# A change to a kernel

A Trainium2 kernel in Tile. Each change is traced through the code before it is run; then its result is given, and at the end why.

## The inputs

From the reference program:

~~~python
D_MODEL = 1024
BATCH = 1
SEQ = 512
DEPTH = 2
GRID_W = 64
CTX_LEN = 256
EPS = 1e-6
CONV_DIM = 512
CONV_WIDTH = 31
MLSTM_HEADS = 4
MLSTM_QK = 64
MLSTM_V = 128
MLSTM_CHUNK = 64
AB_SIZES = (CONV_DIM, CONV_DIM, MLSTM_HEADS * MLSTM_QK, MLSTM_HEADS * MLSTM_QK,
            MLSTM_HEADS * MLSTM_V, MLSTM_HEADS * MLSTM_V, 4 * MLSTM_HEADS)
AB_IN = sum(AB_SIZES)
AB_OUT = CONV_DIM + MLSTM_HEADS * MLSTM_V
MLA_HEADS = 16
MLA_Q_LORA = 512
MLA_KV_LORA = 256
MLA_NOPE = 64
MLA_ROPE = 32
MLA_V = 64
MLA_QK = MLA_NOPE + MLA_ROPE
MLA_IN = MLA_Q_LORA + MLA_KV_LORA + MLA_ROPE
ROPE_BASE = 10000.0
ATTN_BLOCK = 128
FFN_DIM = 2816
FFN_CONV_WIDTH = 3
DA_HEADS = 4
DA_HEAD_DIM = 64
DA_V_DIM = 2 * DA_HEAD_DIM
DA_QK = 2 * DA_HEADS * DA_HEAD_DIM
DA_WIDTH = DA_HEADS * DA_V_DIM
DIL_GROUPS = ((128, 1), (512, 4), (2048, 16))
DB_HEADS = 8
DB_HEAD_DIM = 64
DB_WIDTH = DB_HEADS * DB_HEAD_DIM
N_BRANCH = 2
FFN_HIDDEN = -(-8 * D_MODEL // (3 * 256)) * 256
Q_BLOCK = 128
def setup_inputs(seed=0):
    out = dict(first_inputs(seed))
    for name, value in second_inputs(seed + 1).items():
        if name != "x":
            out[name + "_2"] = value
    return out
def setup_inputs(seed=0):
    import zlib
    import numpy as np
    out = dict(_drawn_inputs(seed))
    spreads = {}
    factors = {'ab_ln_b': 4.162,
     'mla_q_norm': 8.0,
     'mla_q_gain': 8.0,
     'mla_k_gain': 8.0,
     'ffn_conv_b': 4.343}
    for name, (base, spread) in spreads.items():
        noise = np.random.default_rng([zlib.crc32(name.encode()), seed]).standard_normal(out[name].shape)
        drawn = base * np.exp(spread * noise) if base else spread * noise
        out[name] = jnp.asarray(drawn.astype(out[name].dtype))
    for name, factor in factors.items():
        out[name] = (out[name] * factor).astype(out[name].dtype)
    return out
~~~

## The kernel

This version passes the check below. Parts that the changes do not touch are left out, as marked.

~~~python
import math
from contextlib import ExitStack, contextmanager
from itertools import chain
import numpy as np
import concourse.bass as bass
import concourse.tile as tile
import concourse.bacc as bacc
from concourse import mybir
from concourse.bass_utils import run_bass_kernel_spmd
F32 = mybir.dt.float32
F32R = mybir.dt.float32r
AF = mybir.ActivationFunctionType
ALU = mybir.AluOpType
AX = mybir.AxisListType
PSUM = bass.MemoryType.PSUM
P = 128
D = 1024
KD = 8
T = 512
TC = 256
TA = T + TC
EPS = 1e-6
# ... lines 23 to 109 left out
def host(inputs):
# ... lines 111 to 161 left out
    for l in range(2):
        for n, up, dn in (("f", "ffn_w_in", "ffn_w_out"), ("s", "w_gate_up_2", "w_down_2")):
# ... lines 164 to 169 left out
            for kt in PARTS:
                out.append(_chunks(wd[k0 * P : (k0 + kt) * P], kt, 256).reshape(-1))
# ... lines 172 to 177 left out
    hp = np.concatenate([np.arange(64), 64 + rp])
    wq = g["mla_w_uq"][0].reshape(512, 16, 96)[:, :, hp].reshape(512, 4, 384)
# ... lines 180 to 183 left out
    for l in range(2):
# ... lines 185 to 188 left out
        qs = []
        for gi in range(3):
            b = 1536 * (gi + 1)
            qs.append(w[:, b : b + 512].reshape(D, 4, P))
            qs.append(w[:, b + 512 : b + 1024].reshape(D, 4, P))
            vs.append(w[:, b + 1024 : b + 1536])
        a[f"d_v{l}"] = _chunks(np.concatenate(vs, 1), 2, 512)
        a[f"l_qk{l}"] = _chunks(np.stack(qs, 2).reshape(D, 3072), 8, P)
        gt = w[:, 6144:].reshape(D, 2, 8, P).transpose(0, 2, 1, 3).reshape(D, 2048)
        a[f"d_gt{l}"] = _chunks(gt, 8, P)
        a[f"d_wab{l}"] = _chunks(np.concatenate([g["w_a_2"][l], g["w_b_2"][l]], 0), 8, P)
        a[f"d_wo{l}"] = _chunks(g["w_out_2"][l], 8, P)
    return a
class Prog:
    def __init__(self, tc, I, dbg=None):
# ... lines 204 to 210 stand in the diff
        return self.par_t[:rows, o + lo : o + (w if hi is None else hi)]
    def con(self, n):
        o, w = _CON[n]
        return self.con_t[:, o : o + w]
    def dump(self, name, aps):
        if self.dbg is None or name not in self.dbg:
            return
        for i, ap in enumerate(aps):
# ... lines 219 to 222 left out
    def small(self, shape, name, dtype=F32):
        self.cnt += 1
        return self.sm.tile(shape, dtype, name=f"{name}_{self.cnt}", tag=name)
    def ps(self, tag="mm"):
        self.cnt += 1
        return self.psp.tile([P, 512], F32, name=f"ps_{tag}_{self.cnt}", tag=tag)
    def tl(self, pool, shape, tag, dtype=F32, bufs=None):
        self.cnt += 1
        return pool.tile(shape, dtype, name=f"{tag}_{self.cnt}", tag=tag, bufs=bufs)
    def raw(self, src, n=WC, pool=None):
# ... lines 233 to 235 left out
    def weights(self, src, n=WC, lo=None):
# ... lines 237 to 239 left out
        self.nc.scalar.copy(h[:, :n], r[:, :n])
        (lo or self.nc.vector).tensor_tensor(l[:, :n], r[:, :n], h[:, :n].bitcast(F32), ALU.subtract)
        return h, l
    def split(self, *a, **k):
        self.split_g(*a, **k)()
    def split_g(self, hi, lo, src, scale=None, bias=None):
        nc = self.nc
        if bias is not None:
            nc.scalar.activation(hi, src, AF.Identity, bias=bias)
            return lambda: nc.vector.scalar_tensor_tensor(lo, src, bias, hi.bitcast(F32), ALU.add, ALU.subtract)
        if scale is not None:
            nc.scalar.activation(hi, src, AF.Copy, scale=scale)
            return lambda: nc.vector.scalar_tensor_tensor(lo, src, scale, hi.bitcast(F32), ALU.mult, ALU.subtract)
        nc.scalar.copy(hi, src)
        return lambda: nc.vector.tensor_tensor(lo, src, hi.bitcast(F32), ALU.subtract)
    def pin(self, ins):
        if self.pinned:
            self.tc.keep_in_program_order(ins)
        return ins
    def by_parts(self, parts, units, cost, make, factor, loop):
        left, each = iter(()), 0
        self.pinned = True
        for a, b in parts:
            t, at = 0, self.LOOP
            for u in units:
                t += cost(a, b) / 2400
                while at + each / 2 < t + 0.4 and next(left, 0) != 0:
                    at += each
                make(u, a, b)
                at = max(at, t + 0.4) + each / 3
            next(left, None)
            R = factor(a, b)
            for _ in left:
                pass
            left, each = loop(R, a, b), (b - a) * 1.13 / 256
        for _ in left:
            pass
        self.pinned = False
    LOOP = 4.0
    def mm3(self, out, a, b, first, last):
        mm = self.nc.tensor.matmul
        mm(out, a[0], b[0], start=first, stop=False)
# ... lines 282 to 290 stand in the diff
            self.run_t += x.shape[-1]
# ... lines 292 to 303 stand in the diff
        n = len(wts)
        for k, (wh, wl, c) in enumerate(wts):
            xh, xl = rhs[k]
            for (w, x, f, s) in (
                (wh, xh, k == 0, False), (wh, xl, False, False), (wl, xh, False, k == n - 1)
            ):
                for o, (lo, hi) in zip(outs, segs):
# ... lines 311 to 314 left out
    def fmk_g(self, src, rhs, segs, tag="mm", every=0):
        wh, wl = self.weights(src)
        return (yield from self.fm_g([(wh, wl, P * k) for k in range(KD)], rhs, segs, P, tag, every))
    @staticmethod
    def whole(g):
        while True:
            try:
                next(g)
            except StopIteration as e:
                return e.value
    def fm(self, *a, **k):
        return self.whole(self.fm_g(*a, **k))
# ... lines 327 to 333 stand in the diff
            for o, lhs in zip(outs, lhss):
                ah, al = lhs[k]
                mm(o[:, :n], ah, wh[:, ws], start=(k == 0), stop=False)
                mm(o[:, :n], ah, wl[:, ws], start=False, stop=False)
                mm(o[:, :n], al, wh[:, ws], start=False, stop=(k == len(wts) - 1))
        return outs
    def rstd(self, blocks, dim, eps, name, more=None):
        nc = self.nc
        n = len(blocks)
        st = self.ps("st")
        for i, b in enumerate(blocks):
# ... lines 345 to 353 left out
    def rstd_of(self, ss, n, dim, eps, name):
        nc = self.nc
        v = self.small([P, n], "rv_" + name)
        self.pin(nc.vector.tensor_scalar(v, ss, 1.0 / dim, eps, ALU.mult, ALU.add))
        r = self.small([P, n], "rs_" + name)
        self.pin(nc.gpsimd.tensor_tensor(r, v, self.nhalf[:, :n], ALU.pow))
        return r
    def over(self, cols, out, mat="I"):
        for i, c in enumerate(cols):
# ... lines 363 to 380 left out
    def factor(self, S, a, b):
        cols = [(i * P, i * P + P) for i in range((b - a) // P)]
        r = self.rstd([S[0][:, a + i : a + j] for i, j in cols], D, EPS, "x2", [S[1][:, i:j] for i, j in cols])
        one = self.last_mm
        R = self.ps("st")
        self.over([r[:, i : i + 1] for i in range(len(cols))], R)
        self.pins, self.run_t = [(self.PIN[0], one), (self.PIN[1], self.last_mm)], 0
# ... lines 388 to 394 left out
        nc.scalar.activation(th, cs, AF.Tanh, scale=0.5)
# ... lines 396 to 400 left out
    def ada_first(self, d, pool, mp):
        nc = self.nc
        ps = self.ps("ad")
# ... lines 404 to 411 left out
        nc.scalar.copy(row, ps[:, :256])
# ... lines 413 to 422 left out
    def ada(self, layer, ch):
        nc = self.nc
        ps = self.ps("ad")
# ... lines 426 to 437 left out
        nc.scalar.copy(row, ps)
# ... lines 439 to 445 left out
            mod[:, 4 * ch : 4 * ch + 4, :], mp[:, :8].rearrange("p (j i) -> p j i", i=2),
            self.par(f"ada_b{layer}", 4 * ch, 4 * ch + 4).unsqueeze(2).to_broadcast([P, 4, 2]), ALU.add,
        )
        if ch in (2, 3, 8, 9):
            nc.vector.tensor_scalar_add(mod[:, 4 * ch : 4 * ch + 4, :], mod[:, 4 * ch : 4 * ch + 4, :], 1.0)
        yield
    def fill(self, us):
# ... lines 453 to 461 stand in the diff
    def side(self, n=1):
        for _ in range(n):
            next(self.side_work, None)
    def m(self, layer, s, d, i):
        return self.mod[layer][:, 8 * s + d, i : i + 1]
    def first(self):
        nc, tc, I = self.nc, self.tc, self.I
        mm = nc.tensor.matmul
        hs = self.h_tiles(TA)
        with tc.tile_pool(name="n0", bufs=2) as tp, tc.tile_pool(name="raw0", bufs=self.RAW0) as rp:
            self.load_x()
            nc.sync.dma_start(self.con_t, I["con"])
            acc = [self.tl(tp, [P, TA], "sqacc") for _ in range(2)]
# ... lines 475 to 482 left out
            R = [self.ps("st") for _ in range(2)]
# ... lines 484 to 488 left out
            lat = [self.ps(t) for t in ("mm", "mm", "ml")]
            ctx = [self.ps("ml") for _ in range(2)]
            outs = [(lat[0], ctx[0][:, :TC]), (lat[1], ctx[1][:, :TC]), (lat[2],), (ctx[0][:, TC:],)]
            def product(k, u, segs):
                wh, wl, m = ws[min(u, 2)]
                w = slice(m * k, m * k + m)
                xh, xl = hs[k]
                for wt, x, f, e in ((wh, xh, k == 0, False), (wh, xl, False, False), (wl, xh, False, k == KD - 1)):
                    for o, (a, b) in zip(outs[u], segs):
                        mm(o[:m, : b - a], wt[:, w], x[:, a:b], start=f, stop=e)
            for k in range(KD):
# ... lines 500 to 502 left out
                for (a, b), i in zip(self.SEG, (0, 1)):
# ... lines 504 to 506 left out
                    self.split(hs[k][0][:, a:b], hs[k][1][:, a:b], t[:, a:b], bias=self.m(0, 0, k, i))
# ... lines 508 to 513 left out
    def turn(self, layer, s, hs, acc, tile):
        return layer, s, hs, [acc, None], tile, TA - acc.shape[1]
# ... lines 516 to 535 left out
    def staged(self, srcs, rhs, ctx=False):
        mm = self.mm
# ... lines 538 to 551 left out
        first = [self.ps() for _ in srcs[:2]]
# ... lines 553 to 559 left out
    def mixer0(self, hs, made):
        nc, tc, I = self.nc, self.tc, self.I
        SEG = self.SEG
        with tc.tile_pool(name="m0a", bufs=1) as mp, tc.tile_pool(name="m0t", bufs=2) as tp:
            def pair():
# ... lines 565 to 576 left out
            def work():
                for j in range(4):
                    accs.append((yield from self.conv_g(mp, j, hs, cw, None if j else made)))
                yield
                for j in range(4):
                    if j == self.NORM:
                        yield from self.conv_norm(mp, accs, mixc)
                    t = pair()
                    o = yield from self.fmk_g(I["ab_fm"][12 + j], hs, SEG, every=2)
                    for q, u in zip(o, t):
                        nc.scalar.activation(u, q[:, : u.shape[1]], AF.Tanh, scale=0.5)
                    th.append(t)
                    yield
# ... lines 590 to 615 left out
            for j in range(4):
                hl = [self.tl(self.hp, [P, TA], "h", F32R) for _ in range(2)]
# ... lines 618 to 652 left out
        for _ in range(n):
# ... lines 654 to 696 left out
    def conv_norm(self, mp, accs, mix):
# ... lines 698 to 707 left out
            l, c = self.ps("st"), self.ps("st")
# ... lines 709 to 711 left out
        st = self.ps("st")
# ... lines 713 to 716 left out
        R = both(mu)
# ... lines 718 to 731 left out
        R = both(self.rstd([q[:, o : o + P] for o in offs], 512, EPS, "c6"))
# ... lines 733 to 737 left out
        for j in range(4):
# ... lines 739 to 746 left out
            hl = [self.tl(mp, [P, TA], tag, F32R, bufs=n) for _ in range(2)]
# ... lines 748 to 750 left out
    def gates0(self, mp, tp, G16):
        nc = self.nc
        pt = self.ps("st")
        for tb in range(6):
            nc.tensor.transpose(pt[:, 16 * tb : 16 * tb + 16], G16[:, tb * P : tb * P + P], self.con("I")[:16, :16])
# ... lines 756 to 765 left out
        nc.scalar.activation(e, e, AF.Exp, scale=-1.0)
# ... lines 767 to 778 left out
        for dst, src in ((LI, lambda tb, d: gt[:, tb, d, 0, :]), (LF, lambda tb, d: f[:, tb, d, :])):
            nc.gpsimd.memset(dst, 0.0)
            for a, b, s0 in ((0, TC, 0), (TC, TA, 2)):
                o = self.ps("st")
                for i in range((b - a) // P):
                    sb = s0 + i
                    nc.tensor.matmul(o[0:4, i * P : i * P + P], src(sb, 0), self.con("I"), start=True, stop=True)
# ... lines 786 to 799 left out
        for xi, src in enumerate((LI, LF, F_)):
            o = self.ps("st")
            for sb in range(6):
                nc.tensor.transpose(o[:, 36 * sb : 36 * sb + 36], src[:, sb * P : sb * P + P], self.con("I")[:36, :36])
            nc.scalar.copy(T3[:, xi].rearrange("p t c -> p (t c)"), o[:, :216])
        o = self.ps("st")
# ... lines 806 to 821 left out
    def mlstm(self, tp, q, k_, v1, gate, th):
# ... lines 823 to 827 left out
                l, c = self.ps("st"), self.ps("st")
# ... lines 829 to 838 left out
        for h in range(4):
# ... lines 840 to 843 left out
            for ib in range(6):
                o = ib * P
                qi = qc[:, o : o + P] if ib < 2 else ql[:, o - TC : o - TC + P]
# ... lines 847 to 881 left out
                if ib == 3 and h < 3:
                    nxt = spread(h + 1)
# ... lines 884 to 901 left out
            def end(h=h, hs=hs, ss=ss):
                rs = self.rstd_of(ss, 6, 128, EPS, "l6")
# ... lines 904 to 906 left out
                for (a, b), t in zip(self.SEG, th[h]):
                    pt = self.ps("st")
                    for i in range((b - a) // P):
                        nc.tensor.transpose(pt[:, i * P : i * P + P], hs[:, a // P + i, :], self.con("I"))
                    nc.vector.scalar_tensor_tensor(t, t, 1.0, pt[:, : b - a], ALU.add, ALU.mult)
        end()
    def conv_ffn(self, layer, hs, ctx, begin, sq, loop=None):
        nc, tc, I = self.nc, self.tc, self.I
        segs = self.SEG if ctx else self.SEG[:1]
        lo = 0 if ctx else TC
        W = TA - lo
        up = I[f"fup{layer}"]
        with tc.tile_pool(name=f"f{layer}", bufs=1) as fp:
# ... lines 920 to 924 left out
            first = self.staged([up[i] for i in range(3)], hs, ctx)
# ... lines 926 to 961 left out
        src = self.I[f"fdn{layer}"][off + m2 * P * n : off + (m2 + 1) * P * n].rearrange("(p c) -> p c", p=P)
        return self.weights(src, n)
    def ffn_pair(self, fp, layer, j, og, ov, segs, lo, W):
# ... lines 965 to 975 left out
        nc.scalar.activation(t, y, AF.Square, scale=math.sqrt(0.044715))
        nc.vector.scalar_tensor_tensor(t, t, 1.0, y, ALU.add, ALU.mult)
        nc.scalar.activation(t, t, AF.Tanh, scale=GELU_C)
# ... lines 979 to 982 left out
        hl = (self.tl(fp, [P, W], "hid", F32R, bufs=16), self.tl(fp, [P, W], "hid", F32R, bufs=16))
        self.split(hl[0], hl[1], t)
        return hl
    def ffn_down(self, layer, hid, w, m2, segs, lo, after=None):
# ... lines 987 to 1001 left out
    def mixer1a(self, mp, hs):
        nc, tc, I = self.nc, self.tc, self.I
        SEG = self.SEG
        if True:
# ... lines 1006 to 1009 left out
            with tc.tile_pool(name="m1t", bufs=2) as tp, self.psums(5, 3):
# ... lines 1011 to 1020 left out
                for o, (a, b) in zip(self.fm([(wh, wl, 32 * k) for k in range(KD)], hs, SEG, m=32), SEG):
                    nc.scalar.copy(kr[:, a:b], o[:32, : b - a])
                pt = self.ps("st")
                for tb in range(6):
                    nc.tensor.transpose(pt[:, 32 * tb : 32 * tb + 32], kr[:, tb * P : tb * P + P], self.con("I")[:32, :32])
                k0 = self.tl(tp, [P, 6, 32], "k0")
                nc.scalar.copy(k0.rearrange("p t c -> p (t c)"), pt[:, :192])
                ksq = self.tl(tp, [P, 6, 32], "ksq")
                nc.vector.tensor_tensor(ksq, k0, k0, ALU.mult)
                nc.vector.tensor_reduce(krs, ksq, AX.X, ALU.add)
                tabs = {}
                for n in ("q", "k"):
                    tb_ = mp.tile([P, 4, 4, 16], F32, name=f"rt_{n}")
                    g = self.par(f"{n}_rope")
                    for i, (cs, lo) in enumerate((("mcos", 0), ("msin", 16), ("msin", 0), ("mcos", 16))):
# ... lines 1036 to 1048 left out
                for k in range(4):
                    (o,) = self.fmk(I["m_cq"][k], hs, SEG[:1])
                    self.split(cq[k][0], cq[k][1], o, scale=self.par("q_norm", k, k + 1))
# ... lines 1052 to 1056 left out
                        nc.gpsimd.tensor_tensor(acc[:, :T], acc[:, :T], s[:, :T], ALU.add)
                rq = self.rstd([acc[:, i * P : i * P + P] for i in range(4)], 512, EPS, "rq")
            self.lat = (cq, ckv, KR, krs, rc, rq, tabs)
    def mixer1b(self, m1, h2):
        nc, tc, I = self.nc, self.tc, self.I
# ... lines 1062 to 1070 stand in the diff
                        yield from q
                        yield from kv
                    else:
                        for n in (2, 1, 1, 1, 1):
                            for _ in range(n):
                                next(kv)
                            next(q, None)
# ... lines 1078 to 1110 stand in the diff
                    lambda: self.tl(tp, [P, 6, 256], "pT", bufs=3)[:, 0],
                )
                def unit(d, a, b):
                    w = ws[d // 4]
                    (o,) = self.fm([(w[0], w[1], 512 * k + P * (d % 4)) for k in range(2)], ohl, [(a - TC, b - TC)])
# ... lines 1116 to 1124 left out
    def mla_kv(self, tp, qd, ckv, rc, KR, krs, Ks, Vs):
        nc = self.nc
        w = self.weights(self.I["m_ukv"][qd])
        for tb in range(6):
            sl = slice(tb * P, tb * P + P)
            (o,) = self.tm([[(c[0][:, sl], c[1][:, sl]) for c in ckv]], [(w[0], w[1], 512 * k) for k in range(2)], 512)
            v = self.tl(tp, [P, 256], "V", bufs=12)
            nc.scalar.activation(v, o[:, 256:512], AF.Copy, scale=rc[:, tb : tb + 1])
            k = self.tl(tp, [P, 4, 96], "K", bufs=11)
# ... lines 1134 to 1138 left out
            ss = self.small([P, 4], "kss")
            nc.vector.tensor_reduce(ss, sq[:, :, 0:64], AX.X, ALU.add)
# ... lines 1141 to 1147 left out
            Ks.append(k)
            Vs.append(v)
            yield
    def mla_q(self, tp, qd, cq, rq, tab, Qs, scs):
        nc = self.nc
        ws = [self.weights(self.I["m_uq"][qd * 2 + i], 768) for i in range(2)]
        for tb in range(4):
            sl = slice(tb * P, tb * P + P)
# ... lines 1156 to 1159 left out
            q = self.tl(tp, [P, 4, 96], "Q", bufs=8)
            nc.scalar.activation(q.rearrange("p h c -> p (h c)"), o[:, :384], AF.Copy, scale=rq[:, tb : tb + 1])
            sq = self.tl(tp, [P, 4, 96], "qsq")
            nc.scalar.activation(sq, q, AF.Square)
            ss = self.small([P, 4], "kss")
            nc.vector.tensor_reduce(ss, sq, AX.X, ALU.add)
            r = self.rstd_of(ss, 4, 96, EPS, "k4")
            sc = self.tl(self.sm, [P, 2, 4], "qsc", bufs=8)
# ... lines 1168 to 1171 left out
            for i, src in enumerate((r1, r2, r1, r2)):
# ... lines 1173 to 1175 left out
            Qs.append(q)
            scs.append(sc)
            yield
    def mla_turn(self, tp, K, Q, h0, out):
        nc = self.nc
        ident = self.con("I")
        for h in (h0, h0 + 1):
            kt = self.tl(tp, [96, TA], "kT", bufs=4)
            for a, n in ((0, 4), (4, 2)):
                pt = self.ps("st")
                for i in range(n):
                    nc.tensor.transpose(pt[:96, i * P : i * P + P], K[a + i][:, h, :], ident)
                dst, src = kt[:, a * P : (a + n) * P], pt[:96, : n * P]
                if a == 0:
                    nc.scalar.activation(dst, src, AF.Copy, scale=self.par("k_gain", rows=96))
                else:
                    nc.vector.tensor_scalar_mul(dst, src, self.par("k_gain", rows=96))
            qt = self.tl(tp, [96, T], "qT", bufs=4)
            pt = self.ps("st")
            for i in range(4):
# ... lines 1196 to 1254 stand in the diff
        return g, xg, tile2, sq
    def pre_x(self, st, k, a, b):
        self.pre_part(st, k, a - TC, b - TC)
    def pre_part(self, st, k, a, b):
        low = self.pre_g(st, k, a, b)
        self.pin(low())
    def pre_g(self, st, k, a, b):
# ... lines 1262 to 1264 left out
        low = self.split_g(xg[k][0][:, a:b], xg[k][1][:, a:b], x, scale=self.par(g, k, k + 1))
# ... lines 1266 to 1287 left out
    def make_R(self, acc):
        r = self.rstd([acc[:, i * P : i * P + P] for i in range(4)], D, EPS, "x4")
        Rp = self.ps("st")
        self.over([r[:, i : i + 1] for i in range(4)], Rp)
        R = self.tl(self.xgp, [P, T], "R", bufs=1)
        self.nc.scalar.copy(R, Rp)
        return R
    def rope(self, ap, ps):
        nc = self.nc
        out = self.tl(ap, [P, T], "qk", bufs=self.QK)
        nc.scalar.copy(out, ps)
# ... lines 1299 to 1307 left out
    def mixer2(self, l, xg, acc, after):
        nc, tc, I = self.nc, self.tc, self.I
        av = acc.rearrange("p (i b) -> p i b", b=4)
        R = self.make_R(acc)
# ... lines 1312 to 1318 left out
        with tc.tile_pool(name=f"ma{l}", bufs=2) as ap:
# ... lines 1320 to 1348 left out
            def gates(d):
                for i in range(2):
                    yield from project(I[f"d_gt{l}"][2 * d + i], gts[d], gate)
            def stack(h):
                self.until(lambda: len(dq[h]) == 2)
# ... lines 1354 to 1356 left out
            for i, (o,) in enumerate(self.staged(srcs[:3], xg)):
                dq[i // 2].append(rope(o))
            def work():
                yield from project(srcs[3], dq[1], rope)
                yield from self.values(ap, l, 0, xg, nat, r, 0, va)
                for i in range(4, 8):
                    yield from project(srcs[i], dq[i // 2], rope)
                yield from self.values(ap, l, 1, xg, win, r, 8, vw)
                yield from self.values(ap, l, 2, xg, cls, r, 4, v1)
                for i in range(24):
                    if i == 8:
                        yield from self.values(ap, l, 3, xg, cls, r, 4, v2)
                    yield from project(I[f"l_qk{l}"][i], lq[i // 6], rope)
                for d in range(3):
                    yield from gates(d)
            def units():
                for h in range(4):
                    for qb in range(4):
                        if (h, qb) == (3, 3):
                            self.until(lambda: len(lq[0]) == 6)
                        yield 1, self.FILL[0], self.diff_unit(ap, h, qb, qk[h], va, lam, of[h], sub)
                        if (h, qb) == (0, 1):
                            qk[1] = stack(1)
                        if qb == 3 and h < 2:
                            qk[h + 2] = stack(h + 2)
                        elif qb == 3:
                            t = four(h % 2)
                            if h == 2:
                                nc.sync.dma_start(t, I["dmask"])
                                qk["dm"] = t
                            else:
                                of.extend(t[:, i] for i in range(4))
                for hp in range(4):
                    pT = []
                    for u in range(8):
                        if u == self.READY:
                            self.until(lambda: hp == 3 or len(lq[hp + 1]) == 6)
                        yield 2, self.FILL[1 + (hp > 0)], self.dil_unit(
                            ap, hp, u // 4, u % 4, lq[hp], (vw, v1, v2), qk["dm"], of[4 + hp], pT
# ... lines 1396 to 1407 stand in the diff
            S = [self.tl(ap, [P, T], "rsw", bufs=3), None]
            def made(o, d, a, b):
                self.add_sq(S, d, o, a, lambda: self.tl(ap, [P, T], "p", bufs=4))
                nc.scalar.copy(ys[d][:, a:b], o)
            for d in range(5):
# ... lines 1413 to 1418 left out
            def unit(d, a, b):
                w = ws[d - 5]
                (o,) = self.fm([(w[0], w[1], P * k) for k in range(KD)], mg, [(a, b)])
# ... lines 1422 to 1427 left out
    def until(self, cond):
        while not cond():
            self.step()
    def merge(self, ap, l, gates, gts, of):
        nc, I = self.nc, self.I
        o2 = []
        for k in range(8):
            tags = ("v", 12) if k < 6 else ("qk", self.QK)
            hl = [self.tl(ap, [P, T], tags[0], F32R, bufs=tags[1]) for _ in range(2)]
            self.split(hl[0], hl[1], of[k])
            o2.append(hl)
        lows = [self.tl(ap, [P, 4, T], "pT", F32R) for _ in range(2)]
        rest = self.tl(ap, [P, 4, T], "of", F32R, bufs=1)
        mg = []
        for d in range(KD):
            wh, wl = self.weights(I[f"d_wab{l}"][d])
            g = gts[d]
            for i in range(2):
                (q,) = self.fm([(wh, wl, P * k) for k in range(4 * i, 4 * i + 4)], o2[4 * i : 4 * i + 4], [(0, T)])
                nc.vector.scalar_tensor_tensor(g[i], g[i], 1.0, q, ALU.add, ALU.mult)
            nc.gpsimd.tensor_tensor(g[0], g[0], g[1], ALU.add)
            hl = [self.tl(ap, [P, T], "od", F32R, bufs=4) if d < 4 else rest[:, d - 4], lows[d // 4][:, d % 4]]
            self.split(hl[0], hl[1], g[0], scale=0.5)
            mg.append(hl)
# ... lines 1452 to 1468 left out
    def values(self, ap, l, vi, xg, blocks, r, r0, out):
        nc = self.nc
        mm = self.mm
        outs = [self.ps() for _ in blocks]
        for c in range(4):
            wh, wl = self.weights(self.I[f"d_v{l}"][4 * vi + c])
            for kk in range(2):
                k = 2 * c + kk
                ws = slice(512 * kk, 512 * kk + 512)
                for o, block in zip(outs, blocks):
# ... lines 1479 to 1484 left out
        for i, o in enumerate(outs):
            v = self.tl(ap, [P, T], "v", bufs=12)
            if i % 2:
                nc.scalar.activation(v, o, AF.Copy, scale=r[:, r0 + i : r0 + i + 1])
            else:
                nc.vector.tensor_scalar_mul(v, o, r[:, r0 + i : r0 + i + 1])
            out.append(v)
        yield
    def stack(self, ap, t, q, k):
        nc = self.nc
        halves = (slice(0, 64), slice(64, 128))
        def swapped(src):
            sw = self.tl(ap, [P, T], "rsw", bufs=3)
            for c, r in enumerate(halves):
# ... lines 1499 to 1502 left out
        for src, to in ((k, kt), (q, qt)):
            sw = swapped(src)
            for c, r in enumerate(halves):
                nc.scalar.copy(to[r, c], src[r])
                o = halves[1 - c]
                if src is k:
                    nc.gpsimd.tensor_copy(to[o, c], sw[o])
                    nc.vector.tensor_tensor(kl[r], k[r], to[r, c].bitcast(F32), ALU.subtract)
                else:
# ... lines 1512 to 1536 stand in the diff
                retire(fill)
# ... lines 1538 to 1543 stand in the diff
        q, k, kl = qk
        sl = slice(qb * P, qb * P + P)
        sm = self.small([P, 2], "dsm")
        ps_, s_ = [], []
        for c in range(2):
            s = self.ps("st")
            s_.append(s)
            r = slice(64 * c, 64 * c + 64)
            pe(mm(s, q[:, c, sl], k[:, c], start=True, stop=False))
            pe(mm(s, q[r, c, sl], kl[r], start=False, stop=True))
            mx = self.small([P, 1], "mx")
            nc.vector.tensor_reduce(mx, s, AX.X, ALU.max)
            nc.vector.tensor_scalar_mul(mx, mx, -0.125)
            p = self.tl(ap, [P, T], "p", bufs=4)
            nc.scalar.activation(p, s, AF.Exp, bias=mx, scale=0.125, accum_out=sm[:, c : c + 1])
            ps_.append(p)
            if c == 0:
                yield
        rs = self.small([P, 2], "drs")
        nc.vector.reciprocal(rs, sm)
        nc.vector.tensor_tensor(rs[:, 1:2], rs[:, 1:2], lam, ALU.mult)
        nc.vector.tensor_scalar_mul(ps_[1], ps_[1], rs[:, 1:2])
        nc.vector.scalar_tensor_tensor(ps_[0], ps_[0], rs[:, 0:1], ps_[1], ALU.mult, ALU.add)
        yield
        if qb == 0:
            self.aT = self.tl(ap, [P, 4, 4, P], "pT")
            self.ss = self.small([P, 4], "dss")
        aT, ss = self.aT, self.ss
        for kb in range(4):
            pe(nc.tensor.transpose(s_[0][:, kb * P : kb * P + P], ps_[0][:, kb * P : kb * P + P], ident))
        nc.scalar.copy(aT[:, qb].rearrange("p k q -> p (k q)"), s_[0])
        yield
        self.until(lambda: len(va) == 4)
        o = s_[1][:, :P]
        for kb in range(4):
            pe(mm(o, aT[:, qb, kb], va[kb][:, h * P : h * P + P], start=(kb == 0), stop=(kb == 3)))
        nc.scalar.copy(of[:, sl], o)
        nc.scalar.activation(ps_[0][:, :P], o, AF.Square, accum_out=ss[:, qb : qb + 1])
        self.spare = s_[0]
        if qb < 3:
# ... lines 1584 to 1588 left out
        pt = self.spare if h < 3 else self.ps("st")
        for i in range(4):
            pe(nc.tensor.transpose(pt[:, i * P : i * P + P], ov[:, i], ident))
        nc.scalar.activation(of, pt, AF.Copy, scale=sub)
    def dil_unit(self, ap, hp, c, b, t, vs, dm, of, pTs):
        nc, pe = self.nc, self.pe
        mm, ident = nc.tensor.matmul, self.con("I")
        r0 = 64 * c
        cv = [a[r0 : r0 + 64].rearrange("p (i b) -> p i b", b=4) for a in t]
        s = self.ps("st")
# ... lines 1599 to 1609 left out
        mx = self.small([P, 1], "mx")
        nc.vector.tensor_tensor_reduce(p, s, dm[:, b], 1.0, -3e38, ALU.add, ALU.max, mx)
        nc.vector.tensor_scalar_mul(mx, mx, -0.125)
        sm = self.small([P, 1], "sm")
        nc.scalar.activation(p, p, AF.Exp, bias=mx, scale=0.125, accum_out=sm)
        rs = self.small([P, 1], "rsm")
# ... lines 1616 to 1626 left out
        o = self.ps("st")
# ... lines 1628 to 1646 left out
    def ffn2(self, l, xg, acc, nxt, after):
        nc, tc, I = self.nc, self.tc, self.I
        R = self.make_R(acc)
        with tc.tile_pool(name=f"sf{l}", bufs=1) as fp, tc.tile_pool(name=f"st{l}", bufs=2) as tp:
# ... lines 1651 to 1653 left out
            def hidden(g, u):
# ... lines 1655 to 1661 left out
                hl = [self.tl(tp, [P, T], "hid", F32R, bufs=16) for _ in range(2)]
# ... lines 1663 to 1684 left out
            first = [o for (o,) in self.staged([I[f"sup{l}"][i] for i in range(3)], xg)]
# ... lines 1686 to 1706 left out
    def psums(self, mm, st, two=0, **more):
        return Psums(self, dict(mm=mm, st=st, two=two, **more))
    def run(self, out, stop=None):
        nc, tc, I = self.nc, self.tc, self.I
        self.NPOOL = 10
        self.stop = stop
        with (
            tc.tile_pool(name="cons", bufs=1) as cp,
            tc.tile_pool(name="small", bufs=4) as self.sm,
            tc.tile_pool(name="w", bufs=3) as self.wp,
        ):
# ... lines 1718 to 1729 left out
            with tc.tile_pool(name="xl", bufs=8) as self.xlp, ExitStack() as late:
# ... lines 1731 to 1752 left out
        src = self.I["xT"]
# ... lines 1754 to 1758 left out
    def block1(self):
        nc, tc, I = self.nc, self.tc, self.I
        def both():
            return [[c, t] for c, t in zip(self.xc, self.xl)]
        with (
            tc.tile_pool(name="xc", bufs=8) as self.xcp, tc.tile_pool(name="ad", bufs=1) as self.adp,
            tc.tile_pool(name="h1", bufs=16) as self.hp,
        ):
# ... lines 1767 to 1778 left out
            m1 = ExitStack()
            self.mixer1a(m1.enter_context(tc.tile_pool(name="m1", bufs=1, side="right")), st[2])
        self.h2 = ExitStack()
# ... lines 1782 to 1784 left out
class Psums:
# ... lines 1786 to 1797 left out
        self.before = getattr(self.prog, "psp", None)
        self.prog.psp = self
# ... lines 1800 to 1803 left out
        self.prog.psp = self.before
    def tile(self, shape, dt, name, tag):
        return self.pools[tag].tile(shape, dt, name=name, tag=tag)
    def two(self):
        self.prog.cnt += 1
        return self.pools["two"].tile([P, 2, 512], F32, name=f"two_{self.prog.cnt}", tag="two")
def kernel(**inputs):
    arrays = host(inputs)
    nc = bacc.Bacc("TRN2", target_bir_lowering=False, num_devices=1)
    ins = {k: nc.dram_tensor("in_" + k, list(v.shape), F32, kind="ExternalInput").ap() for k, v in arrays.items()}
# ... lines 1814 to 1819 left out
~~~

## The check

Each version is built for the chip and then run in the instruction-level simulator with its race detector on. The run must end, and the outputs must be finite and agree with the reference within bounds. A version can fail by a data race, a semaphore race, a deadlock, NaN or inf, wrong values, a read of memory that it has not written, or a refusal by the build. The simulator fills memory that was never written with NaN and refuses most reads of bytes that still belong to an earlier tile. Tile gives a tile its slot at its first write; tiles of one tag take their slots in the order in which the code first writes them, while other ready work may be reordered; a deadlock over slots is found when the kernel is built.

## Change 1, to the kernel above

~~~diff
--- before.py
+++ after.py
@@ -204,7 +204,8 @@
         self.tc, self.nc, self.I = tc, tc.nc, I
         self.dbg = dbg
         self.pins = []
-        self.pinned = self.strict = False
+        self.pinned = False
+        self.marks = []
         self.cnt = self.cols = self.owed = 0
     def par(self, n, lo=0, hi=None, rows=P):
         o, w = _PAR[n]
@@ -282,9 +283,13 @@
         mm(out, a[0], b[1], start=False, stop=False)
         mm(out, a[1], b[0], start=False, stop=last)
     def pe(self, ins):
-        if self.strict:
-            self.tc.keep_in_program_order(ins)
+        self.last_pe = ins
         return ins
+    def mark(self):
+        self.marks.append(self.last_pe)
+        self.pins = [(0, self.marks[-self.LAG])] if len(self.marks) >= self.LAG else []
+        self.run_t = 0
+    LAG = 6
     def mm(self, out, w, x, **k):
         self.cols += x.shape[-1]
         if self.pins:
@@ -292,12 +297,12 @@
             if len(self.pins) > 1 and self.run_t >= self.pins[1][0]:
                 self.pins.pop(0)
             t, ins = self.pins[0]
-            if t + 12000 < self.run_t:
+            if t + 12000 < self.run_t and not self.marks:
                 self.pins = []
             elif t <= self.run_t:
                 with self.tc.issue_after(ins.ins):
                     return self.nc.tensor.matmul(out, w, x, **k)
-        return self.pe(self.nc.tensor.matmul(out, w, x, **k))
+        return self.nc.tensor.matmul(out, w, x, **k)
     def fm_g(self, wts, rhs, segs, m=P, tag="mm", every=0):
         mm = self.mm
         outs = [self.ps(tag) for _ in segs]
@@ -327,7 +332,7 @@
     def fmk(self, *a, **k):
         return self.whole(self.fmk_g(*a, **k))
     def tm(self, lhss, wts, n, tags=("mm",) * 2 + ("ml",) * 3 + ("st",)):
-        mm = self.nc.tensor.matmul
+        mm = self.mm
         outs = [self.ps(t) for _, t in zip(lhss, tags)]
         for k, (wh, wl, c) in enumerate(wts):
             ws = slice(c, c + n)
@@ -453,9 +458,10 @@
         self.owed += 2400 * us
         while self.owed > 0 and self.step():
             pass
+    WAIT = 1
     def step(self):
         c = self.cols
-        if next(self.side_work, 0) == 0:
+        if next(self.side_work, 0) in (0, self.WAIT):
             return False
         self.owed -= self.cols - c
         return True
@@ -1062,9 +1068,11 @@
         cq, ckv, KR, krs, rc, rq, tabs = self.lat
         if True:
             with tc.tile_pool(name="m1b", bufs=2) as tp, self.psums(2, 2, 2):
-                new, first, nxt = {}, [], []
+                new = [([], [], [], []) for _ in range(4)]
+                turned = [([], []) for _ in range(4)]
+                heads = [[] for _ in range(4)]
+                nxt = []
                 def make(qd):
-                    new[qd] = ([], [], [], [])
                     q = self.mla_q(tp, qd, cq, rq, tabs["q"], *new[qd][2:])
                     kv = self.mla_kv(tp, qd, ckv, rc, KR, krs, *new[qd][:2])
                     if qd:
@@ -1078,33 +1086,49 @@
                         nxt.append(make(1))
                         for _ in range(self.EARLY):
                             next(nxt[0])
-                    yield from self.mla_turn(tp, new[qd][0], new[qd][2], 0, first)
-                def out(qd, ohl):
+                    yield from turn(qd, 0)
+                def turn(qd, i):
+                    return self.mla_turn(tp, new[qd][0], new[qd][2], 2 * i, turned[qd][i])
+                def out(qd):
                     for mg in range(2):
                         w = self.weights(I["m_o"][mg * 4 + qd])
                         for di in range(4):
                             d = 4 * mg + di
-                            (o,) = self.fm([(w[0], w[1], 512 * k + P * di) for k in range(2)], ohl, [(0, T)])
+                            (o,) = self.fm([(w[0], w[1], 512 * k + P * di) for k in range(2)], heads[qd], [(0, T)])
                             xs = self.xs(d, TC, TA)
                             nc.vector.scalar_tensor_tensor(xs, o, self.m(1, 2, d, 0), xs, ALU.mult, ALU.add)
                             yield
+                def work():
+                    for qd in range(4):
+                        while self.at < qd:
+                            yield self.WAIT
+                        yield from turn(qd, 1)
+                        if qd < 3:
+                            yield from make(qd + 1) if qd else nxt[0]
+                        if qd:
+                            yield from out(qd - 1)
+                def units():
+                    for qd in range(4):
+                        self.at = qd
+                        for i in range(2):
+                            self.until(lambda: len(turned[qd][i]) == 2)
+                            if (qd, i) == (3, 0):
+                                m1.close()
+                                self.hp = h2.enter_context(tc.tile_pool(name="h2", bufs=16, side="right"))
+                            for g in range(2):
+                                for h in range(2):
+                                    for qi in range(2):
+                                        yield 1, self.FILLM[qd], self.mla_unit(
+                                            tp, new[qd][1], new[qd][3], i, g, h, qi, turned[qd][i][h], heads[qd]
+                                        )
                 for _ in make(0):
                     pass
-                left = iter(())
-                for qd in range(4):
-                    if qd == 3:
-                        m1.close()
-                        self.hp = h2.enter_context(tc.tile_pool(name="h2", bufs=16, side="right"))
-                    K, V, Q, qs = new.pop(qd)
-                    turned, first, second = first, [], []
-                    self.side_work = chain(
-                        self.mla_turn(tp, K, Q, 2, second),
-                        nxt[0] if qd == 0 else make(qd + 1) if qd < 3 else (), left,
-                    )
-                    ohl = [self.mla_pair(tp, V, qs, 2 * i, kq) for i, kq in enumerate((turned, second))]
-                    self.side(99)
-                    if qd < 3:
-                        left = out(qd, ohl)
+                self.side_work = work()
+                self.owed = 0
+                self.attend(units())
+                while self.step():
+                    pass
+                ohl = heads[3]
                 ws = [self.weights(I["m_o"][mg * 4 + 3]) for mg in range(2)]
                 st = self.turn(
                     1, 3, self.h_tiles(T), self.tl(tp, [P, TA], "p", bufs=4)[:, :T],
@@ -1196,59 +1220,63 @@
                 nc.tensor.transpose(pt[:96, i * P : i * P + P], Q[i][:, h, :], ident)
             nc.scalar.activation(qt, pt[:96], AF.Copy, scale=self.par("q_gain", rows=96))
             out.append((kt, qt))
+            self.cols += 20 * P
             yield
-    def mla_pair(self, tp, V, qs, h0, turned):
-        nc = self.nc
+    FILLM = ((0.8, 0.7, 0.5),) * 4
+    def mla_unit(self, tp, V, qs, pair, g, i, qi, turned, out):
+        nc, pe = self.nc, self.pe
         ident = self.con("I")
-        kT, qT = zip(*turned)
-        hl = [self.tl(tp, [P, T], "mo", F32R, bufs=8) for _ in range(2)]
-        for g in range(2):
-            pTs = []
-            for i, h in enumerate((h0, h0 + 1)):
-                pT = self.tl(tp, [P, 6, 256], "pT", bufs=3)
-                pTs.append(pT)
-                for qi in range(2):
-                    qb = 2 * g + qi
-                    s = self.psp.two()
-                    self.side(1 + (not i and not qi))
-                    for c in range(2):
-                        nc.tensor.matmul(
-                            s[:, c, :384], qT[i][:, qb * P : qb * P + P], kT[i][:, c * 384 : c * 384 + 384],
-                            start=True, stop=True,
-                        )
-                    mx = self.small([P, 1], "mx")
-                    nc.vector.tensor_reduce(mx, s[:, :, :384], AX.XY, ALU.max)
-                    nb = self.small([P, 1], "nb")
-                    nc.vector.tensor_tensor(nb, mx, qs[qb][:, 1, h : h + 1], ALU.mult)
-                    p = self.tl(tp, [P, TA], "p", bufs=4)
-                    sm = self.small([P, 1], "sm")
-                    nc.scalar.activation(
-                        p.rearrange("p (c n) -> p c n", c=2), s[:, :, :384], AF.Exp, bias=nb,
-                        scale=qs[qb][:, 0, h : h + 1], accum_out=sm,
-                    )
-                    rs = self.small([P, 1], "rsm")
-                    nc.vector.reciprocal(rs, sm)
-                    nc.vector.tensor_scalar_mul(p, p, rs)
-                    for a, n in ((0, 4), (4, 2)):
-                        pt = self.ps("st")
-                        for j in range(n):
-                            nc.tensor.transpose(pt[:, j * P : j * P + P], p[:, (a + j) * P : (a + j + 1) * P], ident)
-                        dst = pT[:, a : a + n, qi * P : qi * P + P]
-                        src = pt[:, : n * P].rearrange("p (k q) -> p k q", k=n)
-                        if (a == 0) == (qi == 0):
-                            nc.vector.tensor_copy(dst, src)
-                        else:
-                            nc.scalar.copy(dst, src)
-            o = self.ps()[:, :256]
-            for kb in range(6):
-                for i, h in enumerate((h0, h0 + 1)):
-                    nc.tensor.matmul(
-                        o[64 * i : 64 * i + 64], V[kb][:, 64 * h : 64 * h + 64],
-                        pTs[i][:, kb, :], start=(kb == 0), stop=(kb == 5),
-                    )
-            qs_ = slice(g * 256, g * 256 + 256)
-            self.split(hl[0][:, qs_], hl[1][:, qs_], o)
-        return hl
+        kT, qT = turned
+        h = 2 * pair + i
+        qb = 2 * g + qi
+        s = self.psp.two()
+        for c in range(2):
+            pe(nc.tensor.matmul(
+                s[:, c, :384], qT[:, qb * P : qb * P + P], kT[:, c * 384 : c * 384 + 384], start=True, stop=True
+            ))
+        mx = self.small([P, 1], "mx")
+        nc.vector.tensor_reduce(mx, s[:, :, :384], AX.XY, ALU.max)
+        nb = self.small([P, 1], "nb")
+        nc.vector.tensor_tensor(nb, mx, qs[qb][:, 1, h : h + 1], ALU.mult)
+        p = self.tl(tp, [P, TA], "p", bufs=4)
+        sm = self.small([P, 1], "sm")
+        nc.scalar.activation(
+            p.rearrange("p (c n) -> p c n", c=2), s[:, :, :384], AF.Exp, bias=nb, scale=qs[qb][:, 0, h : h + 1],
+            accum_out=sm,
+        )
+        rs = self.small([P, 1], "rsm")
+        nc.vector.reciprocal(rs, sm)
+        nc.vector.tensor_scalar_mul(p, p, rs)
+        yield
+        if qi == 0:
+            if i == 0:
+                self.pTs = []
+            self.pTs.append(self.tl(tp, [P, 6, 256], "pT", bufs=3))
+        pTs = self.pTs
+        for b, (a, n) in enumerate(((0, 4), (4, 2))):
+            pt = s[:, b]
+            for j in range(n):
+                pe(nc.tensor.transpose(pt[:, j * P : j * P + P], p[:, (a + j) * P : (a + j + 1) * P], ident))
+            dst = pTs[i][:, a : a + n, qi * P : qi * P + P]
+            src = pt[:, : n * P].rearrange("p (k q) -> p k q", k=n)
+            if (a == 0) == (qi == 0):
+                nc.vector.tensor_copy(dst, src)
+            else:
+                nc.scalar.copy(dst, src)
+        yield
+        if (i, qi) != (1, 1):
+            return
+        if g == 0:
+            out.append([self.tl(tp, [P, T], "mo", F32R, bufs=8) for _ in range(2)])
+        o = self.ps()[:, :256]
+        for kb in range(6):
+            for c in range(2):
+                pe(nc.tensor.matmul(
+                    o[64 * c : 64 * c + 64], V[kb][:, 128 * pair + 64 * c : 128 * pair + 64 * c + 64],
+                    pTs[c][:, kb, :], start=(kb == 0), stop=(kb == 5),
+                ))
+        qs_ = slice(g * 256, g * 256 + 256)
+        self.split(out[pair][0][:, qs_], out[pair][1][:, qs_], o)
     HALF = ((0, 256), (256, 512))
     def pre(self, g, tile2, sq):
         xg = [[self.tl(self.xgp, [P, TX], "xg", F32R) for _ in range(2)] for _ in range(KD)]
@@ -1396,12 +1424,10 @@
                         )
             self.side_work = work()
             self.owed = 0
-            self.strict = True
             self.fill(self.FILL[3][0])
             qk[0] = stack(0)
             self.fill(self.FILL[3][1])
             self.attend(units())
-            self.strict = False
             self.side(999)
             mg = self.merge(ap, l, gates, gts, of)
             ys = [self.tl(ap, [P, T], "v", bufs=12) for _ in range(KD)]
@@ -1512,25 +1538,28 @@
                     nc.scalar.copy(to[o, c], sw[o])
                     nc.vector.tensor_tensor(to[o, c], sw[o], to[o, c].bitcast(F32), ALU.subtract)
         return qt, kt, kl
-    FILL = ((1.2, 3.7, 1.2, 1.2), (3, 2, 1), (2, 1.2, 0.7), (4, 12))
+    FILL = ((1.2, 3.7, 1.2, 1.2), (3.5, 2.2, 1.2), (2, 1.2, 0.7), (4, 12))
     READY = 5
     def attend(self, units):
         now, late = [], None
+        def stage(u):
+            next(u, 0)
+            self.mark()
         def retire(fill):
             nonlocal late
             u = now.pop(0)
-            next(u, 0)
+            stage(u)
             self.fill(fill[1])
-            next(u, 0)
+            stage(u)
             if late:
-                next(late, 0)
+                stage(late)
             late = u
             self.fill(fill[2])
         for ahead, fill, u in units:
-            next(u)
-            if ahead == 1:
+            stage(u)
+            if len(fill) > 3:
                 self.fill(fill[3])
-                next(u)
+                stage(u)
             now.append(u)
             self.fill(fill[0])
             if len(now) > ahead:
@@ -1538,6 +1567,7 @@
         while now:
             retire(fill)
         next(late, 0)
+        self.marks, self.pins = [], []
     def diff_unit(self, ap, h, qb, qk, va, lam, of, sub):
         nc, pe = self.nc, self.pe
         mm, ident = nc.tensor.matmul, self.con("I")
~~~

### Trace

1. The diff in order.
- `__init__`: `strict` goes, `marks` arrives.
- `pe`/`mark`/`mm`: `pe` only records `last_pe`; `mark` pins later `mm` calls behind the sixth-last mark; `mm` no longer calls `pe`.
- `tm`: matmuls go through `self.mm`, so they add to `self.cols` and take pins.
- `step`: returns False on `WAIT` (1) as well as on exhaustion.
- `mixer1b`: per-quad lists `new`, `turned`, `heads`; side work `work()`, main stream `units()`, driven by `attend`.
- `mla_turn`: adds `20 * P` columns per head.
- `mla_unit` replaces `mla_pair`: score PSUM `two` is reused for the transposes; tags `p`, `pT`, `mo`, `mm`.
- `mixer2`, `FILL`, `attend`: `strict` removed, budgets changed, the extra stage keyed on `len(fill) > 3`, marks cleared at the end.

2. Is `last_pe` set before the first `mark()`? `stage` runs `next(u, 0)` first, and the first stage of `mla_unit` issues `pe(nc.tensor.matmul(...))`. `marks[-self.LAG]` is guarded by a length test. Every pin names an instruction already traced, so `issue_after` edges run forward in program order. No cycle from them alone.

3. Is `len(fill) > 3` the same choice as before for the old callers? `diff_unit` passes `FILL[0]` with four numbers and gets the extra stage; `dil_unit` passes three and does not. `FILLM` rows have three, so `mla_unit` gets three stages: scores and softmax, transposes, product. With `ahead` = 1, unit u+1's scores precede unit u's transposes. Two `two` tiles are live, and the pool has 2. Unit u+2 writes after unit u's transposes are evacuated. That closes.

4. Transposes into `s[:, b]`: s is [P, 2, 512], one bank each; 4 transposes fill 512 columns, 2 fill 256. The scores in it were read by `tensor_reduce` and `activation`, accesses that Tile tracks on the same tile. V columns `128 * pair + 64 * c` equal the old `64 * h` with h = 2·pair + c. Of `pT`'s 3 slots, the pair of one g is read at unit (1,1)'s third stage, before the next g's second tile. Values are kept.

5. Can `until` spin for ever on `WAIT`? `units` sets `self.at = qd` before `until`; `turned[qd][0]` comes from iteration qd-1 and `turned[qd][1]` from iteration qd, both allowed by then. `turned[0][0]` is filled by `for _ in make(0)`. Closed.

6. What does `WAIT` do to the budget? `fill` does `self.owed += 2400 * us` and then `while self.owed > 0 and self.step()`. On `WAIT`, `step` returns False before `self.owed -= ...`. The debt is kept and grows until `at` moves.

7. Numbers for quad 0. There are 2·2·2·2 = 16 units. Unit 0 gives only `fill[0]` = 0.8; units 1 to 15 give 0.8+0.7+0.5 = 2.0 each: 30.8 us, or 73920 columns, before `units` is asked for quad 1. Work available in iteration 0:
- `turn(0, 1)`: 2·2560 = 5120.
- make(1), four `mla_q` blocks: contraction 512 is 4 chunks, 3 products, width 384: 4608 each, 18432.
- six `mla_kv` blocks: 2·3·512 = 3072 each, 18432.
- `turn(1, 0)`: 5120.
Total 47104, less what the `EARLY` steps already did (that constant is not printed; call their columns e ≥ 0). So all of V[1] is traced, and the debt on reaching quad 1 is at least 73920 − 47104 = 26816, plus e.

8. The first moves of quad 1: `self.at = 1`, `turned[1][0]` is ready, `stage(u)` runs unit 16's scores, then `fill(0.8)`: debt 28736 + e. At this point unit 15 of quad 0 has done only its first stage; its transposes and product come in the following `retire`. The burst takes `turn(1, 1)`: 23616 + e left. `make(2)` does q first: 18432, leaving 5184 + e. Then `mla_kv` block 0: 2112 + e. Still positive, so block 1: −960 + e. Then unit 15's second stage, `fill(0.7)` adds 1680, the debt is at least 720, so block 2 as well. Only then does unit 15's third stage trace `o = self.ps()[:, :256]`. A larger e only adds blocks.

9. Can those V blocks get slots? `v = self.tl(tp, [P, 256], "V", bufs=12)`: V[0] holds 6, V[1] holds 6. A V[2] tile needs a V[0] tile released. Every V[0][kb] is still to be read by unit 15's product, `V[kb][:, 128 * pair + 64 * c : ...]` for kb 0 to 5, with pair 1 and g 1. So `nc.scalar.activation(v, o[:, 256:512], ...)` of block 0 waits for unit 15's product.

10. Does that product have its PSUM slot? `tm` with one lhs takes `self.ps("mm")`; unit 15's o is also tag `mm`. `self.psums(2, 2, 2)` gives `mm` two banks (2 + 2 + 2·2 is all 8 that the Trainium skill's PSUM page counts). Tiles of a tag are first written in code order: block 0's o, block 1's o, block 2's o, then unit 15's o. Blocks 0 and 1 hold both slots until their V copies read them, and those copies wait on step 9. Unit 15's o stands behind them. This is a cycle: V copy → V[0] release → unit 15's product → `mm` slot → V copy.

11. Is there a way out by reordering? Other ready work may move, but the order within tag `mm` is fixed and `V` has no thirteenth slot. V[1] is unreleased, being read by quad 1's units, which are traced later still. The `mla_q` o tiles ahead are not stuck: Q[0] was consumed by both turns, and all quad 0 readers of `qsc` are in first stages already traced.

12. Other slots, briefly. `mo` has 8 and heads[qd] needs heads[qd-2] read by `out(qd-2)`; iteration 1 totals 71680 against a 76800 budget plus the carry, so `out` ends in time. `kT` has 4, and a turn that waits on it holds only `st`, which the units no longer use. No earlier fault shows, and no value error.

13. Forecast: the cycle over `mm` and `V` at the turn from quad 0 to quad 1 follows from printed constants for any e, with a margin of 2112 columns at the first fill. It should be met while the kernel is built, as a slot deadlock. The remaining doubt is the unprinted lines of `Psums` and `mla_kv`.

Verdict before the run: it deadlocks (chance of passing: 13 in 100).

### Result

The version deadlocked.

~~~text
DeadlockException: Deadlock detected!
Tile V_1768_10482 (needed by I-10483, InstActivation from kernel.py::1156) is waiting for a slot of tag 'V' of pool 'm1b' (bufs=12); all of that tag's slots are held by V_1407_9232, V_1414_9254, V_1435_9321, V_1450_9376, V_1465_9431, V_1480_9486, V_1567_9786, V_1580_9821, V_1588_9852, V_1601_9895, V_1617_9947, V_1625_9978.
Tile whi_1956_11165 (needed by I-11167, InstTensorCopy from kernel.py::241) is waiting for a slot of tag 'whi' of pool 'w' (bufs=3); all of that tag's slots are held by whi_1765_10471, whi_1827_10681, whi_1848_10771.
Tile ps_mm_1781_10519 (needed by I-10520, InstMatmult from kernel.py::304) is waiting for a slot of tag 'mm' of pool 'psmm1400' (bufs=2); all of that tag's slots are held by ps_mm_1767_10475, ps_mm_1774_10497.
Tile raw_2048_11481 (needed by I-11482, InstDMACopy from kernel.py::235) is waiting for a slot of tag 'raw' of pool 'w' (bufs=3); all of that tag's slots are held by raw_1955_11163, raw_1958_11169, raw_1993_11307.
Tile pT_1846_10760 (needed by I-10765, InstTensorCopy from kernel.py::1263) is waiting for a slot of tag 'pT' of pool 'm1b' (bufs=3); all of that tag's slots are held by pT_1696_10224, pT_1709_10267, pT_1830_10693.
Tile two_1851_10783 (needed by I-10784, InstMatmult from kernel.py::1234) is waiting for a slot of tag 'two' of pool 'pstwo1401' (bufs=2); all of that tag's slots are held by two_1832_10710, two_1839_10739.
If the tiles on a line above must be live at the same time, raise bufs= for their tag or give some of them another tag.
  line 1845, in kernel: with tile.TileContext(nc, schedule_with_timeline_sim=True) as tc:
~~~

## Trying a fix

Steps 6 to 10 found this: V_1768_10482 waits on twelve held `V` slots, while ps_mm_1767 and ps_mm_1774 fill `mm` and ps_mm_1781 queues behind them. The debt kept across `WAIT` drives `make(2)` ahead of unit 15's product. A repair must drop that debt.

~~~diff
--- before.py
+++ after.py
@@ -462,5 +462,8 @@
     def step(self):
         c = self.cols
-        if next(self.side_work, 0) in (0, self.WAIT):
+        got = next(self.side_work, 0)
+        if got == self.WAIT:
+            self.owed = 0
+        if got in (0, self.WAIT):
             return False
         self.owed -= self.cols - c
~~~

Quad 1 starts without debt. `fill(0.8)` and `fill(0.7)` give 1920 and 1680 columns, one 2560-column head of `turn(1, 1)` each, so unit 15's product is traced before any V[2] block. The same bound keeps `out(2)` behind quad 2's last product. Later quads have 76800 columns for at most 71680 of work. The risk left is in unprinted slot counts, and in `mixer2` with its larger `FILL` and no `strict`, which the build never reached. Chance of passing: 71 in 100.

The patched version passed the check.

The run confirms that the patched version builds and agrees with the reference; it was not run on a chip. The patch cures the fault and gives up only a catch-up burst after a pause. Clearing `self.owed` at `self.at = qd` would be another place. "A repair must drop that debt" is too strict for the deadlock alone: enough further `V` slots, where memory allows them, would break this cycle too, but the kept debt would still trace `out(2)` too early, as shown below. "which the build never reached" is too wide: the message comes from `with tile.TileContext`, on leaving which the traced code is ordered, so `mixer2` had been traced.

## Why change 1 failed

The rule that decides the case comes from the check's own text: tiles of one tag are first written in the order in which the code writes them. Work that waits for a slot of one tag must therefore not hold all the slots of a second tag, or stand before others in its order with no slot yet, where the instruction that would free the first slot still needs that second tag. Here the tags are `V` and `mm`. Before the change, `mla_pair` traced all of a quad's products before the next quad's side work began, and that side work had no budget to save up.

On a chip. The build stops while the instructions are being ordered, so no program exists and nothing reaches a chip.

The trace in hindsight. The forecast of a deadlock was right, and by the true cause. Steps 6 to 10 decided it, and their numbers hold: 73920 − 47104 = 26816; 28736 − 5120 − 18432 − 2·3072 = −960; + 1680 = 720.

Step 7 left `EARLY` open as e, which only raises the debt. The result settles what step 13 left in doubt about the unprinted lines: twelve `V` slots and two `mm` slots are named as held. Unit 15's product is not named in the message, but the `pT` line bears out its place in the cycle: two `pT` tiles numbered before the stuck `V` tile are still held, and only a unit's product reads `pT` tiles there.

Step 12's "no value error" is false, because the trace did not follow the debt to quad 3. Had the build got past the first cycle, each of quads 1 and 2 would have added 76800 − 71680 = 5120 columns, so quad 3 would have begun with at least 37056. The first fill makes that 38976, which covers `turn(3, 1)` at 5120 and all of `out(2)` at 8·3072 = 24576. All of `out(2)` would then be traced before unit 47's third stage, so it would read columns 256 to 511 of `heads[2][1]` before the code that writes them. The deadlock hides this in the run. The patch removes it as well, since unit 47's product is again traced before `out(2)`, and the patched version passed with nothing changed but the handling of the debt.

To carry over. Where a change paces side work by a budget and lets that work pause for the main stream, add up the debt kept across the pause. Then check whether the burst after it traces tiles ahead of the main-stream instruction that must release their slots, or reads ahead of the one that must write their data.
